# A change to a kernel

A Trainium2 kernel in raw Bass. Each change is traced through the code before it is run; then its result is given, and at the end why.

## The inputs

From the reference program:

~~~python
D_MODEL = 4096
BATCH = 1
SEQ = 256
DEPTH = 1
MLA_HEADS = 16
Q_LORA_RANK = 1024
KV_LORA_RANK = 512
QK_NOPE_DIM = 128
QK_ROPE_DIM = 64
QK_HEAD_DIM = QK_NOPE_DIM + QK_ROPE_DIM
V_HEAD_DIM = 128
MLA_WIDTH = MLA_HEADS * V_HEAD_DIM
ROPE_THETA = 10000.0
Q_BLOCK = 128
DIL_GROUPS = ((128, 1), (512, 4), (2048, 16))
N_DIL_GROUPS = 3
DSWA_HEADS_PER_GROUP = 8
DSWA_HEADS = N_DIL_GROUPS * DSWA_HEADS_PER_GROUP
DSWA_HEAD_DIM = 128
DSWA_QKV_WIDTH = DSWA_HEADS * DSWA_HEAD_DIM
DSWA_WIDTH = DSWA_HEADS_PER_GROUP * DSWA_HEAD_DIM
REL_BUCKETS = 32
REL_MAX_DISTANCE = 1024
DEEPNORM_ALPHA = (2.0 * DEPTH) ** 0.25
DEEPNORM_BETA = (8.0 * DEPTH) ** -0.25
LN_EPS = 1e-5
RMS_EPS = 1e-6
NEG_INF = -1e30
IN_SPLITS = (
    Q_LORA_RANK,
    KV_LORA_RANK + QK_ROPE_DIM,
    DSWA_QKV_WIDTH,
    DSWA_QKV_WIDTH,
    DSWA_QKV_WIDTH,
    MLA_WIDTH,
    DSWA_WIDTH,
    D_MODEL,
    D_MODEL,
)
IN_WIDTH = sum(IN_SPLITS)
DSWA_V_START = IN_OFFSETS[3]
~~~

The reference program's inputs, by name, type and shape:

~~~text
x: float32 [1, 256, 4096]
emb_ln_g: float32 [4096]
emb_ln_b: float32 [4096]
rel_bias: float32 [32, 24]
w_in: float32 [1, 4096, 22080]
q_a_norm_g: float32 [1, 1024]
w_q_b: float32 [1, 1024, 3072]
kv_a_norm_g: float32 [1, 512]
w_kv_b: float32 [1, 512, 4096]
w_o_mla: float32 [1, 2048, 4096]
w_o_dswa: float32 [1, 1024, 4096]
w_out: float32 [1, 4096, 4096]
ln_g: float32 [1, 4096]
ln_b: float32 [1, 4096]
~~~

## The kernel

This version passes the check below. Parts that the changes do not touch are left out, as marked.

~~~python
import numpy as np
from contextlib import ExitStack, contextmanager
import concourse.bass as bass
from concourse import mybir
F32 = mybir.dt.float32
F32R = mybir.dt.float32r
ALU = mybir.AluOpType
ACT = mybir.ActivationFunctionType
AX = mybir.AxisListType
P = 128
D = 4096
SEQ = 256
TT = SEQ // P
Q_RANK, KV_RANK = 1024, 512
# ... lines 15 to 27 left out
COL_DQ = COL_KVA + KV_RANK + ROPE
# ... lines 29 to 34 left out
RES, LEN = TT, P
NDR, NDL = 2 * RES - 1, 2 * LEN - 1
ROWLEN = NDR * NDL
PITCH = 768
CW = 512
RING = 4
XPARTS = D // CW
AHEAD = 3
Z_CUTS = (0, 2, 4, 8, 16, 24, 32)
WARM = 3
KT = D // P
QUAD = CW // HD
UNIT_Q = 2 * QHD
KV_PAIRS, OTHER_PAIRS, GATE_PAIRS = 6, 4, 7
PAIRS = KV_PAIRS + OTHER_PAIRS + GATE_PAIRS
QUADS = KT // 2
BLOCK_COLS = [COL_DK + CW * n for n in range(2 * KV_PAIRS)] + [COL_DQ + 4 * CW, COL_DQ + 5 * CW, COL_GD, COL_GD + CW] \
    + [COL_GM + CW, COL_GM + 2 * CW, COL_GM + 3 * CW, COL_RD + 7 * CW] \
    + [COL_RM + CW * n for n in range(8)] + [COL_RD + CW * n for n in range(1, 7)]
# ... lines 54 to 63 stand in the diff
    return (0, 2)[g] if g < 2 else (g - NQ + 1) % HIS
def hi_user_before(g):
    users = [n for n in range(max(0, g - 2 * HIS), g) if hi_buffer(n) == hi_buffer(g)]
    return users[-1] if users else None
def sevens_before(g):
    return sum(is_seven(n) for n in range(g))
def splits_before(g):
    return g + sevens_before(g)
def pair_loads(p):
    return [(0, 2, BLOCK_COLS[2 * p])] if BLOCK_COLS[2 * p + 1] == BLOCK_COLS[2 * p] + CW else \
        [(i, 1, BLOCK_COLS[2 * p + i]) for i in range(2)]
def quad_arrivals(g):
    return 16 * sum(len(pair_loads(n // QUADS)) for n in range(g % RAWS, g + 1, RAWS))
def first_sums(g):
    return 16 * sum(is_seven(n) for n in range(g % RAWS, g + 1, RAWS))
def gated_pieces(p):
    if p < KV_PAIRS + OTHER_PAIRS - 1:
        return ()
    return (1, 2) if p == KV_PAIRS + OTHER_PAIRS - 1 else (1, 2, 4)
# ... lines 83 to 93 left out
def bucket_table():
# ... lines 95 to 103 left out
    for g, (window, dil) in enumerate(GROUPS):
# ... lines 105 to 111 left out
class Section:
    def __init__(self, name, turns, chunks):
        self.name, self.turns, self.chunks = name, turns, chunks
        self.per_slot, self.per_chunk = sum(c.slots for c in chunks), len(chunks)
def sections():
# ... lines 117 to 121 left out
    half = (KV_RANK + ROPE) // 2
# ... lines 123 to 126 left out
    out = [
        Section("start", None,
                [full(COL_QA, 0, "hT")]
                + [Chunk("in", COL_KVA + half * n, 0, "h", KT // 2, 2, half, s) for n, s in ((0, "qa0"), (1, "kva0"))]
                + [full(COL_QA + CW, 0, "kva1")]),
# ... lines 132 to 144 left out
    for s in out:
        s.slot0, s.chunk0 = slot, chunk
        slot += s.per_slot * (s.turns or 1)
        chunk += s.per_chunk * (s.turns or 1)
        assert s.slot0 % RING == 0 and s.per_slot % RING == 0
        assert s.turns is None or s.per_chunk % 2 == 0
    return out, slot, chunk
SECTIONS, NSLOTS, NCHUNKS = sections()
SEC = {s.name: s for s in SECTIONS}
# ... lines 154 to 162 left out
def slots_of(section):
    n = 0
    for ci, c in enumerate(section.chunks):
        for j in range(c.slots):
            yield c, ci, j, n
            n += 1
class Steps:
    def __init__(self, engine, sem):
        self.engine, self.sem, self.n, self.i, self.per = engine, sem, 0, None, 0
    def enter(self, i, per):
        self.i, self.per, self.base = i, per, self.n
    def leave(self, turns_):
        if self.i is not None:
            assert self.n - self.base == self.per, (self.sem, self.n - self.base)
            self.n = self.base + self.per * turns_
            self.i = None
    def done(self, ins):
        ins.then_inc(self.sem, 1)
        self.n += 1
    def wait(self):
# ... lines 183 to 189 stand in the diff
ROWS = ROWS_LO + 3
def z_piece_of(k):
    return [n for n, end in enumerate(Z_CUTS[1:]) if k < end][0]
def bias_dmas(head):
    return TT if head < QUAD else 1
def bias_arrivals(head):
    return 16 * sum(bias_dmas(n) for n in range(head + 1) if n % 2 == head % 2)
def program(nc, x, emb_g, emb_b, rel_bias, w_in, qa_g, w_qb, kva_g, w_kvb, w_om, w_od, w_out, ln_g, ln_b, out):
    ident_c = nc.inline_tensor(np.eye(P, dtype=np.float32), name="identity_const").ap()
    rope_c = nc.inline_tensor(rope_table(), name="rope_const").ap()
    bucket_c = nc.inline_tensor(bucket_table(), name="bucket_const").ap()
    group_c = nc.inline_tensor(np.repeat(np.eye(NG, dtype=np.float32), GH, axis=1), name="group_const").ap()
# ... lines 202 to 207 stand in the diff
        base = (nc.sbuf_base + 31) // 32 * 32
# ... lines 209 to 218 stand in the diff
        oper_lo = sb("oper_lo", OPER + 32 * K, [P, KT, SEQ], F32R)
        w_raw = sb("w_raw", RINGS, [P, RING, 2 * CW])
        w_hi = sb("w_hi", RINGS + 16 * K, [P, RING, 2 * CW], F32R)
        w_lo = sb("w_lo", RINGS + 32 * K, [P, RING, 2 * CW], F32R)
        x_sb = sb("x_sb", R_A, [P, TT, D])
        am_hi = sb("am_hi", R_A, [P, MLA_HEADS, SEQ], F32R)
        am_lo = sb("am_lo", R_A + 16 * K, [P, MLA_HEADS, SEQ], F32R)
        resid = sb("resid", R_A, [P, TT, D])
        bucket_sb = sb("bucket_sb", R_B, [BUCKETS + NG, ROWLEN])
# ... lines 228 to 242 stand in the diff
        b_hi = sb("b_hi", R_B, [P, GH, SEQ], F32R)
        b_lo = sb("b_lo", R_B + 8 * K, [P, GH, SEQ], F32R)
        ln_g_row = sb("ln_g_row", R_B, [P, D])
        h_val = sb("h_val", R_C, [P, 4, SEQ])
        gm_sb = sb("gm_sb", R_C, [P, TT, MLA_W])
        gm_sig = sb("gm_sig", R_A, [P, 3, TT, CW])
        kva_hi = sb("kva_hi", R_C + 16 * K, [P, KV_RANK // P, SEQ], F32R)
        kva_lo = sb("kva_lo", R_C + 20 * K, [P, KV_RANK // P, SEQ], F32R)
        qa_sb = sb("qa_sb", R_C + 24 * K, [P, TT, Q_RANK])
        q_nope = sb("q_nope", R_C + 24 * K, [P, TT, 2, NOPE])
        q_rope = sb("q_rope", R_C + 26 * K, [P, TT, 2, ROPE])
        v_sb = sb("v_sb", R_C + 27 * K, [P, TT, 2, HD])
        qn_hi = sb("qn_hi", R_C + 29 * K, [P, 2, SEQ], F32R)
        a_sb = sb("a_sb", R_C, [P, TT, CW])
        dv_sb = sb("dv_sb", R_C + 4 * K, [P, TT, CW])
        dqT = sb("dqT", R_C + 8 * K, [P, QUAD, SEQ])
        dkT = sb("dkT", R_C + 12 * K, [P, QUAD, SEQ])
        o_sb = sb("o_sb", R_C + 16 * K, [P, NG, TT, QUAD, HD])
        gate_sb = sb("gate_sb", R_C + 28 * K, [P, TT, CW])
        dk_sb = sb("dk_sb", R_C + 28 * K, [P, TT, CW])
        ln_raw = sb("ln_raw", R_C, [ROWS, D])
        ln_rows_sb = sb("ln_rows_sb", R_C + 16 * K, [ROWS, D], F32R)
        o = SMALL
        ident = sb("ident", o, [P, P])
        rope_sb = sb("rope_sb", o + 512, [P, 2, TT, ROPE])
        kpeT = sb("kpeT", o + 1536, [P, SEQ], F32R)
        NV = 2 * KT + Q_RANK // P + KV_RANK // P
        gains = sb("gains", o + 2560, [P, NV])
        stat = sb("stat", o + 2880, [P, 16])
        pair = sb("pair", o + 3264, [P, TT, 2])
# ... lines 273 to 280 left out
        kva_sb = sb("kva_sb", TAIL + 1024, [P, TT, KV_RANK + ROPE])
# ... lines 282 to 293 left out
        qrope = sb("qrope", R_C + 31 * K, [P, TT, 2, ROPE])
# ... lines 295 to 298 left out
        stage = [sb(f"stage{n}", R_B + (4 + 8 * n) * K, [P, TT, CW]) for n in range(2)]
# ... lines 300 to 306 left out
        acc = [ctx.enter_context(nc.psum_tensor(f"acc{n}", [P, TT, CW], F32)) for n in range(2)]
        BK = [ctx.enter_context(nc.psum_tensor(f"bank{n}", [P, CW], F32)) for n in range(4)]
        bA, bB, bC, bD = BK
        def sem(name):
            return ctx.enter_context(nc.semaphore(name))
        w_loaded = [sem(f"w_loaded{n}") for n in range(RING)]
        w_hi_ready, w_lo_ready, slot_done, acc_free = (sem(n) for n in ("w_hi_ready", "w_lo_ready", "slot_done", "acc_free"))
        x_loaded = [sem(f"x_loaded{n}") for n in range(XPARTS)]
        consts_loaded, bias_in = sem("consts_loaded"), sem("bias_in")
        vector_step, pool_step, sqrt_ready, var_ready = (sem(n) for n in ("vector_step", "pool_step", "sqrt_ready", "var_ready"))
        gains_ps, gains_ready = sem("gains_ps"), sem("gains_ready")
        z_ready, hT_ps, hT_hi, hT_val, hT_lo = (sem(n) for n in ("z_ready", "hT_ps", "hT_hi", "hT_val", "hT_lo"))
        rows_ps, rows_ready, rows_ready2, rows_stored = (sem(n) for n in ("rows_ps", "rows_ready", "rows_ready2", "rows_stored"))
        sumsq_ready, normed, nT_ps, nT_hi, nT_val, nT_lo = (sem(n) for n in ("sumsq_ready", "normed", "nT_ps", "nT_hi", "nT_val", "nT_lo"))
        kpe_roped, kpe_ps, kpe_hi_ready, kpe_lo_ready = (sem(n) for n in ("kpe_roped", "kpe_ps", "kpe_hi_ready", "kpe_lo_ready"))
        gate_sig, gm_loaded, gm_gated = sem("gate_sig"), sem("gm_loaded"), sem("gm_gated")
        (q_evac, q_roped, qnT_ps, qpT_ps, knT_ps, qn_hi_ready, qp_hi_ready, kn_hi_ready, qk_lo_ready, scores, negmax, probs_ready,
         probsT_ps, probsT0, probsT1, o_ps, gated_ready, gT_ps, am_hi_ready, am_lo_ready) = (
            sem(n) for n in ("q_evac", "q_roped", "qnT_ps", "qpT_ps", "knT_ps", "qn_hi_ready", "qp_hi_ready", "kn_hi_ready",
                             "qk_lo_ready", "scores", "negmax", "probs_ready", "probsT_ps", "probsT0", "probsT1", "o_ps",
                             "gated_ready", "gT_ps", "am_hi_ready", "am_lo_ready"))
        (dT_ps, dTA_ready, dTB_ready, dscores, dnegmax, dprobs_ready, dprobsT_ps, dprobsT_ready, do_ps, do_ready,
         mdiff_ready, mexp_ready, mix_ready, bT_ps, b_hi_ready, b_lo_ready) = (
            sem(n) for n in ("dT_ps", "dTA_ready", "dTB_ready", "dscores", "dnegmax", "dprobs_ready", "dprobsT_ps",
                             "dprobsT_ready", "do_ps", "do_ready", "mdiff_ready", "mexp_ready", "mix_ready", "bT_ps",
                             "b_hi_ready", "b_lo_ready"))
        dk_loaded, dv_loaded, dq_loaded, gd_loaded, ym_stored = (
            sem(n) for n in ("dk_loaded", "dv_loaded", "dq_loaded", "gd_loaded", "ym_stored"))
        sig_m_loaded, ym_loaded = ([sem(f"{name}{n}") for n in range(2)] for name in ("sig_m_loaded", "ym_loaded"))
        bias_loaded = [sem(f"bias_loaded{n}") for n in range(2)]
        (r_sig, merged, mT_ps, m_hi, m_lo, h_done, ln_zeroed, ln_raw_loaded, ln_hi, ln_lo,
         last_ps, last_taken, shift_ready, shift_ps, shift_rows_ready, offsets_ps, y_done, stored) = (
            sem(n) for n in ("r_sig", "merged", "mT_ps", "m_hi", "m_lo", "h_done",
# ... lines 340 to 346 stand in the diff
            sem(n) for n in ("t_step", "t_made", "t_hi_ready", "t_lo_ready", "sum_step", "sums_ready", "q_hi_ready", "q_lo_ready",
                             "quad_done", "p1_out", "u_done", "c_done", "c_gated", "blocks_stored", "fourth_stored", "raw_free",
                             "sig_d_loaded"))
        emb_loaded, x_again, ln_g_loaded = ([sem(f"{name}{n}") for n in range(2)] for name in ("emb_loaded", "x_again", "ln_g_loaded"))
        x_rows = x[0].rearrange("(p t) d -> p t d", t=TT)
        out_rows = out[0].rearrange("(p t) d -> p t d", t=TT)
        weights = {"in": w_in[0], "qb": w_qb[0], "kvb": w_kvb[0], "om": w_om[0], "od": w_od[0], "out": w_out[0]}
        left = {"h": (oper_hi, oper_lo), "qa": (qa_hi, qa_lo), "kva": (kva_hi, kva_lo), "am": (am_hi, am_lo),
                "b": (b_hi, b_lo)}
        block = ctx.enter_context(nc.Block())
        def tok(t):
            return slice(t * P, (t + 1) * P)
        def offsets(t, n):
            return (acc[0][:, 0, :], acc[0][:, 1, :], bA[:, :], bB[:, :], bC[:, :], acc[1][:, 0, :], acc[1][:, 1, :])[(t * LAST_BLOCKS + n) % 7]
        def store(engine, t, first, n):
            cols = slice(first * CW, (first + n) * CW)
            engine.wait_ge(y_done, t * LAST_BLOCKS + first + n)
            engine.dma_start(out_rows[:, t, cols], resid[:, t, cols]).then_inc(stored, 16)
        side_banks = [b[:, :] for b in BK]
        acc_banks = [acc[n][:, t, :] for n in range(2) for t in range(TT)]
# ... lines 367 to 370 left out
        def slot_index(section, i, n):
            return at(i, section.per_slot, section.slot0 + n)
        def chunk_index(section, i, ci):
            return at(i, section.per_chunk, section.chunk0 + ci)
        def wait_slot_done(engine, section, i, n):
            engine.wait_ge(slot_done, at(i, section.per_slot, section.slot0 + n + 1))
        def wait_before_rewrite(engine, semaphore, section, i, n):
            if i is not None or section.slot0 + n >= RING:
                engine.wait_ge(semaphore, at(i, section.per_slot, section.slot0 + n - RING + 1))
        def merge_block(i, c):
            return 7 if c.side == "yd_last" else int(c.side[2:])
        def merged_tiles(i, c, j):
            return slice(4 * merge_block(i, c) + 2 * (j - 2), 4 * merge_block(i, c) + 2 * (j - 1))
        def chunk_ahead(si, n):
            s = SECTIONS[si]
            if n < s.per_slot:
                return [c for c, ci, j, m in slots_of(s) if m == n][0]
            if si + 1 == len(SECTIONS) or s.name == "start":
                return None
            c = SECTIONS[si + 1].chunks[0]
            assert s.turns is None or (c.kt, c.width) == (s.chunks[0].kt, s.chunks[0].width)
            return c
        @block.sync
        def _(sp):
            for n in range(XPARTS):
                cols = slice(n * D // XPARTS, (n + 1) * D // XPARTS)
                sp.dma_start(x_sb[:, :, cols], x_rows[:, :, cols]).then_inc(x_loaded[n], 16)
            sp.wait_ge(x_loaded[XPARTS - 4], 16)
            def quad_loads():
                for g in range(NQ):
# ... lines 401 to 410 stand in the diff
                        sp.wait_ge(raw_free, g - RAWS - (g - RAWS) // QUADS)
                    for i, n, col in pair_loads(p):
                        rows = w_in[0][2 * q * P:(2 * q + 2) * P, col:col + n * CW]
                        sp.dma_start(q_raw[g % RAWS].rearrange("p (a i) n -> p a (i n)", a=2)[:, :, i * CW:(i + n) * CW],
                                     rows.rearrange("(a p) n -> p a n", p=P)).then_inc(q_loaded[g % RAWS], 16)
                sp.wait_ge(quad_done, NQ - 2)
            for s in SECTIONS:
                if s.name == "gates":
                    quad_loads()
                with turns(nc, sp, s) as i:
                    first = [c.col if i is None else sp.snap(i * c.per + c.col) for c in s.chunks]
                    bare = [m for c, _, j, m in slots_of(s) if i is not None and j == 0 and c.col == 0]
                    for c, ci, j, n in slots_of(s):
                        if n not in bare:
                            wait_before_rewrite(sp, w_lo_ready, s, i, n + 1 if n + 1 in bare else n)
                        if s.name == "gates" and n == 3:
                            sp.wait_ge(quad_done, NQ - 1)
                        rows = weights[c.w][j * c.kt * P:(j + 1) * c.kt * P]
                        cols = rows[:, bass.ds(first[ci], c.width)]
                        ring = w_raw[:, n % RING, 0:c.kt * c.width].rearrange("p (a n) -> p a n", a=c.kt)
                        sp.dma_start(ring, cols.rearrange("(a p) n -> p a n", p=P)).then_inc(w_loaded[n % RING], 16)
            for piece in LAST_STORES[0::2]:
                store(sp, *piece)
            sp.wait_ge(stored, 16 * len(LAST_STORES))
        @block.tensor
        def _(pe):
            def product(s, i, c, ci, j, n):
                if j == 0 and (i is not None or s.chunk0 + ci >= 2):
                    pe.wait_ge(acc_free, at(i, s.per_chunk, s.chunk0 + ci - 1))
                pe.wait_ge(w_lo_ready, at(i, s.per_slot, s.slot0 + n + 1))
                hi, lo = left[c.left]
                result = acc[(s.chunk0 + ci) % 2]
# ... lines 443 to 452 left out
                ins.then_inc(slot_done, 1)
# ... lines 454 to 457 left out
            def direct_quad(p, q):
                g = p * QUADS + q
                raw_lo, hi = q_low[g % RAWS], q_hi[hi_buffer(g)]
                banks = direct_banks(p)
                pe.wait_ge(q_lo_ready, splits_before(g + 1))
                if q:
# ... lines 464 to 466 left out
                    ins.then_inc(raw_free, 1)
                    for i, t, a in parts:
                        y, k = banks[2 * i + t], 2 * q + a
                        pe.matmul(y, oper_hi[:, k, tok(t)], hi[:, 2 * a + i, :], start=False, stop=False)
                        ins = pe.matmul(y, oper_lo[:, k, tok(t)], hi[:, 2 * a + i, :], start=False, stop=q == QUADS - 1 and a == 1)
# ... lines 472 to 485 left out
            def seven_quad(p, q):
                g, n = p * QUADS + q, SEVEN.index(q)
                raw_lo, hi = q_low[g % RAWS], q_hi[hi_buffer(g)]
                sum_lo = q_sum_low[sevens_before(g) % 2]
                first, last = n == 0, n == len(SEVEN) - 1
                p2, p3, p4, x = direct_banks(p)
                p1, p6, p7, p5 = mixed_banks(p)
                if p == 0 and first:
                    pe.wait_ge(acc_free, 4)
                    pe.wait_ge(t_lo_ready, len(SEVEN))
# ... lines 496 to 499 left out
                four = ((p1, oper_hi[:, k1, tok(0)], oper_lo[:, k1, tok(0)]), (p5, t_hi[:, n, 0, :], t_lo[:, n, 0, :]),
                        (p2, oper_hi[:, k2, tok(0)], oper_lo[:, k2, tok(0)]), (p4, t_hi[:, n, 3, :], t_lo[:, n, 3, :]))
                for m, (y, b_hi_, b_lo_) in enumerate(four):
                    ins = pe.matmul(y, b_hi_, raw_lo[:, m, :], start=m < 2 and first, stop=False)
                ins.then_inc(raw_free, 1)
                for m, (y, b_hi_, b_lo_) in enumerate(four):
# ... lines 506 to 508 left out
                three(p6, t_hi[:, n, 2, :], t_lo[:, n, 2, :], hi[:, 4, :], sum_lo[:, 0, :], first, last)
                three(p7, t_hi[:, n, 1, :], t_lo[:, n, 1, :], hi[:, 5, :], sum_lo[:, 1, :], first, last)
                three(p3, oper_hi[:, k2, tok(1)], oper_lo[:, k2, tok(1)], hi[:, 6, :], sum_lo[:, 2, :], False, False).then_inc(quad_done, 1)
            def column_pairs():
                pe.wait_ge(nT_val, KV_RANK // P)
                pe.wait_ge(kpe_lo_ready, 1)
                for p in range(PAIRS):
                    for q in range(QUADS):
                        if q in SEVEN:
# ... lines 518 to 522 left out
            def last_slots(s, j0):
                for t in range(TT):
                    for j in range(j0, KT // 2):
                        if t == 0:
                            pe.wait_ge(w_lo_ready, s.slot0 + j + 1)
                        for a in range(2):
                            k, y = 2 * j + a, acc[1][:, t, :]
# ... lines 530 to 545 left out
            def first_product(j, c):
# ... lines 547 to 552 left out
                for a in range(2):
                    for t in range(TT):
                        y, k = acc[0][:, t, :], 2 * j + a
# ... lines 556 to 560 left out
                for a in range(2):
                    for t in range(TT):
                        y, k = acc[0][:, t, :], 2 * j + a
                        ins = pe.matmul(y, oper_lo[:, k, tok(t)], wh[a], start=False, stop=k == KT - 1)
                ins.then_inc(slot_done, 1)
# ... lines 566 to 582 left out
            def mla_side(step, unit1, head1, chunks):
                if step == 1:
                    pe.wait_ge(q_roped, unit1)
                    pe.wait_ge(acc_free, chunks)
# ... lines 587 to 630 left out
            def heads_T(g, i, free):
                pe.wait_ge(acc_free, free)
# ... lines 633 to 635 left out
                for n, (src, bank) in enumerate(((dk_sb, bA), (dk_sb, bB), (a_sb, bC), (a_sb, bD))):
# ... lines 637 to 675 left out
            def side(s, i, c, ci, j):
                if c.side == "qa0" and j == 2:
                    bias_rows()
                elif c.side == "kva1":
# ... lines 680 to 685 left out
                    if j == 8:
                        pe.wait_ge(kpe_roped, 1)
                        for t in range(TT):
                            ins = pe.transpose(bC[0:ROPE, tok(t)], kva_sb[:, t, KV_RANK:KV_RANK + ROPE], ident)
                        ins.then_inc(kpe_ps, 1)
                elif c.side == "qa1":
# ... lines 692 to 694 left out
                    if 6 <= j < 10:
                        norm_pair(qa_sb, j - 6, j - 4)
                elif c.side == "gm0" and j == 0:
                    pe.wait_ge(kpe_lo_ready, 1)
                elif c.side in ("mla", "mla_kv", "mla_last"):
                    step = j + 4 if c.side == "mla_kv" else j
                    unit = i if i is not None else MLA_HEADS // 2 - (1 if c.side == "mla_last" else 2)
                    mla_side(step, unit + 1, unit * 2 + 1, unit * 2 + SEC["mla"].chunk0)
# ... lines 703 to 716 left out
                        for t in range(TT):
                            f = 2 * (j - 2) + hh
                            ins = pe.transpose(BK[j - 2][:, hh * SEQ + t * P:hh * SEQ + (t + 1) * P],
                                               ym[merge_block(i, c) % 2][:, t, f * P:(f + 1) * P], ident)
                    ins.then_inc(mT_ps, 1)
            pe.wait_ge(consts_loaded, 80)
            pe.transpose(bD[:, 0:NV], vecs[:, :], ident[0:NV, 0:NV]).then_inc(gains_ps, 1)
            pe.wait_ge(x_loaded[XPARTS - 2], 16)
            for n in range(WARM):
                pe.matmul(bC[:, :], ident[:, :], ident.rearrange("p (a n) -> p a n", a=1).broadcast_to([P, CW // P, P]), start=True, stop=True)
            for s in SECTIONS:
                if s.name == "gates":
                    column_pairs()
                with turns(nc, pe, s) as i:
                    for c, ci, j, n in slots_of(s):
                        if c.side == "hT":
                            if j == 1:
                                pe.wait_ge(gains_ready, 1)
                            first_product(j, c)
# ... lines 736 to 741 stand in the diff
                            pe.wait_ge(b_lo_ready, GH // 2)
                        if s.name == "out0":
                            pe.wait_ge(m_lo, j + 1)
                        if s is SECTIONS[-1] and j >= c.slots - RING:
                            if j == c.slots - RING:
                                last_slots(s, j)
                            continue
                        product(s, i, c, ci, j, n)
                        side(s, i, c, ci, j)
            def shift_to_rows(t):
                pe.wait_ge(shift_ready, t + 1)
                pe.transpose(bD[0:ROWS, tok(t)], shift_cols[:, t, 0:ROWS], ident).then_inc(shift_ps, 1)
            def offset_block(t, n):
                e = t * LAST_BLOCKS + n
                if e == 0:
                    pe.wait_ge(ln_lo, 4)
                pe.wait_ge(shift_rows_ready, t + 1)
                if e in (5, 6):
                    pe.wait_ge(last_taken, e - 4)
# ... lines 761 to 772 left out
        def _(act):
# ... lines 774 to 778 left out
            def split_hi(s, i, c, n):
                act.wait_ge(w_loaded[n % RING], at(i, s.per_slot // RING * 16, ((s.slot0 + n) // RING + 1) * 16))
                wait_before_rewrite(act, slot_done, s, i, n)
# ... lines 782 to 800 left out
            def t_high(n):
                act.wait_ge(t_made, n + 1)
                act.activation(t_hi[:, n, :, :], t_val[:, :, :], ACT.Copy).then_inc(t_hi_ready, 1)
            def quad_high(g):
                r, h = g % RAWS, hi_buffer(g)
                if hi_user_before(g) is not None:
                    act.wait_ge(quad_done, hi_user_before(g) + 1)
                elif g:
                    act.wait_ge(w_lo_ready, SEC["start"].per_slot)
                    act.wait_ge(slot_done, SEC["start"].per_slot - 1)
                if is_seven(g):
# ... lines 812 to 814 left out
                act.activation(q_hi[h][:, 0:4, :], q_raw[r][:, :, :], ACT.Copy).then_inc(q_hi_ready, 1)
                if is_seven(g):
                    act.wait_ge(sums_ready, sevens_before(g) + 1)
                    act.activation(q_hi[h][:, 4:7, :], q_sum[sevens_before(g) % 2][:, :, :], ACT.Copy).then_inc(q_hi_ready, 1)
            def first_product_out(p):
                act.wait_ge(quad_done, p * QUADS + QUADS - 1)
# ... lines 821 to 824 left out
            def gate_pair(p):
                for n in gated_pieces(p):
                    c = {1: c_sb[3], 2: c_sb[2], 4: c_first[:, :, :]}[n]
                    act.wait_ge(c_done, 4 * p + n)
                    act.activation(c, c, ACT.Sigmoid).then_inc(c_gated, 1)
            def column_pairs():
                for g in range(NQ):
                    p, q = g // QUADS, g % QUADS
# ... lines 833 to 838 left out
                act.wait_ge(quad_done, NQ - 1)
                for n in range(AHEAD):
                    split_hi(SEC["gates"], None, SEC["gates"].chunks[0], n)
                gate_pair(PAIRS - 1)
            def norm_val(gain0, b, event):
                act.wait_ge(nT_ps, event + 1)
                for a in range(2):
                    k = 2 * b + a
                    if event >= 2:
                        act.wait_ge(nT_lo, 2 * event + a - 3)
# ... lines 849 to 875 left out
            def att(g, i, j):
                kw = SEQ if g == 0 else P
                if j == 2:
                    for n, (dst, bank) in enumerate(((dkT, bA), (dqT, bC))):
# ... lines 880 to 894 left out
            def side(s, i, c, ci, j, n):
                if (c.side, j) in T_STEPS:
                    t_high(T_STEPS.index((c.side, j)))
# ... lines 898 to 900 left out
                elif c.side == "qa0" and j == 2:
# ... lines 902 to 904 left out
                elif c.side == "kva1":
                    if j == 1:
                        act.wait_ge(acc_free, 3)
                        sums_of_squares(kva_sb, KV_RANK, 0)
# ... lines 909 to 915 left out
                elif c.side == "qa1":
                    if j == 1:
                        act.wait_ge(qa_loaded, 16)
                        sums_of_squares(qa_sb, Q_RANK, 1)
# ... lines 920 to 927 left out
                elif c.side == "gm0" and j == 0:
                    wait_slot_done(act, s, i, n - 1)
                    act.activation(gm_sb[:, :, 0:CW], acc[(s.chunk0 + ci - 1) % 2][:, :, :], ACT.Sigmoid).then_inc(gate_sig, 1)
# ... lines 931 to 950 left out
                elif c.side == "rd0" and j == 0:
                    wait_slot_done(act, s, i, n - 1)
                    act.activation(sig_d, acc[(s.chunk0 + ci - 1) % 2][:, :, :], ACT.Sigmoid).then_inc(r_sig, 1)
# ... lines 954 to 976 left out
            for si, s in enumerate(SECTIONS):
# ... lines 978 to 994 left out
        def _(dve):
            steps = Steps(dve, vector_step)
            def split_lo(s, i, c, n):
                dve.wait_ge(w_hi_ready, at(i, s.per_slot, s.slot0 + n + 1))
                wait_before_rewrite(dve, slot_done, s, i, n)
# ... lines 1000 to 1027 left out
            def evacuate(s, i, n, pieces):
# ... lines 1029 to 1031 left out
                ins.then_inc(acc_free, 1)
            def t_values(n):
                k = 2 * SEVEN[n]
# ... lines 1035 to 1037 left out
                dve.tensor_tensor(h_pair[:, :, :], oper_hi[:, k:k + 2, :].bitcast(F32), oper_lo[:, k:k + 2, :].bitcast(F32),
                                  ALU.add).then_inc(t_step, 1)
                b11, b12, b21, b22 = (h_pair[:, a, tok(t)] for a in range(2) for t in range(TT))
                t1, t3, t2, t4 = (t_val[:, m, :] for m in range(4))
# ... lines 1042 to 1049 left out
            def t_low(n):
                dve.wait_ge(t_hi_ready, n + 1)
                dve.tensor_tensor(t_lo[:, n, :, :], t_val[:, :, :], t_hi[:, n, :, :].bitcast(F32), ALU.subtract).then_inc(t_lo_ready, 1)
            def quad_sums(g):
                r, m = g % RAWS, sevens_before(g)
                raw, out_ = q_raw[r], q_sum[m % 2]
                dve.wait_ge(s1_made[r], first_sums(g))
                if m >= 2:
                    before = [n for n in range(g) if is_seven(n)][-2]
# ... lines 1059 to 1063 left out
            def quad_low(g):
                r, h = g % RAWS, hi_buffer(g)
                dve.wait_ge(q_hi_ready, splits_before(g) + 1)
                if is_seven(g):
                    dve.wait_ge(sums_ready, sevens_before(g) + 1)
                dve.tensor_tensor(q_low[r], q_raw[r], q_hi[h][:, 0:4, :].bitcast(F32), ALU.subtract).then_inc(q_lo_ready, 1)
                if is_seven(g):
# ... lines 1071 to 1073 left out
            def mixed_out(p):
                p1, p6, p7, p5 = mixed_banks(p)
                c0, c1, c2, c3 = c_sb
                dve.wait_ge(p1_out, p + 1)
                dve.tensor_tensor(c1, c0, p6, ALU.add).then_inc(u_done, 1)
                dve.wait_ge(u_done, 4 * p + 1)
                dve.tensor_tensor(c2, c1, p7, ALU.add).then_inc(u_done, 1)
                dve.wait_ge(u_done, 4 * p + 2)
                dve.tensor_tensor(c1, c1, p5, ALU.add).then_inc(u_done, 1)
                dve.tensor_tensor(c3, c2, p5, ALU.add).then_inc(u_done, 1)
            def direct_out(p):
                p2, p3, p4, x = direct_banks(p)
                c0, c1, c2, c3 = c_sb
                dve.wait_ge(quad_done, (p + 1) * QUADS)
                dve.wait_ge(u_done, 4 * (p + 1))
                dve.tensor_tensor(c3, x, c3, ALU.add).then_inc(c_done, 1)
                dve.tensor_tensor(c2, p4, c2, ALU.add).then_inc(c_done, 1)
                dve.tensor_tensor(c0, p2, c0, ALU.add).then_inc(c_done, 1)
                dve.tensor_tensor(c1, p3, c1, ALU.add).then_inc(c_done, 1)
# ... lines 1093 to 1111 stand in the diff
                direct_out(PAIRS - 1)
                split_lo(SEC["gates"], None, SEC["gates"].chunks[0], 2)
            def scale_latent(src, width, event, part):
                if part == 0:
                    dve.wait_ge(sumsq_ready, TT * event)
                    dve.tensor_scalar(stat[:, 0:2], stat[:, 4:6], 1.0 / width, RMS_EPS, ALU.mult, ALU.add).then_inc(var_ready, 1)
                elif part == 1:
                    after_root(event + 1)
                else:
                    for t in range(TT):
                        ins = dve.tensor_scalar(src[:, t, 0:width], src[:, t, 0:width], stat[:, 6 + t:7 + t], None, ALU.mult)
                    ins.then_inc(normed, 1)
            def norm_split(hi, lo, b, event):
                for a in range(2):
                    k, v = 2 * b + a, n_val[:, (2 * event + a) % 4, :]
                    dve.wait_ge(nT_val, 2 * event + a + 1)
                    dve.tensor_copy(hi[:, k, :], v).then_inc(nT_hi, 1)
                    dve.wait_ge(nT_hi, 2 * event + a + 1)
                    dve.tensor_tensor(lo[:, k, :], v, hi[:, k, :].bitcast(F32), ALU.subtract).then_inc(nT_lo, 1)
            def silu(dst, src, sigmoids):
                dve.wait_ge(gate_sig, sigmoids)
                dve.tensor_tensor(dst, dst, src, ALU.mult).then_inc(acc_free, 1)
# ... lines 1134 to 1171 left out
            def evacuate_q(s, i, n):
                wait_slot_done(dve, s, i, n - 1)
                a = acc[SEC["unit0"].chunk0 % 2][:, :, 0:UNIT_Q].rearrange("p t (h d) -> p t h d", h=2)
                unit1 = at(i, 1, {"unit0": 1, "mla": 2, "mla7": 8}[s.name])
                dve.tensor_copy(q_nope, a[:, :, :, 0:NOPE])
                dve.tensor_copy(q_rope, a[:, :, :, NOPE:QHD]).then_inc(acc_free, 1)
            def evacuate_kv(s, i, n):
                wait_slot_done(dve, s, i, n - 1)
                a = acc[(SEC["unit0"].chunk0 + 1) % 2][:, :, :].rearrange("p t (h x d) -> p t h x d", h=2, x=2)
# ... lines 1181 to 1183 left out
                ins.then_inc(acc_free, 1)
            def att(g, s, i, j):
                kw = SEQ if g == 0 else P
                if j == 2:
                    for n, (dst, bank) in enumerate(((dkT, bB), (dqT, bD))):
# ... lines 1189 to 1216 left out
            def side(s, i, c, ci, j, n):
                prev = acc[(s.chunk0 + ci - 1) % 2]
                free1 = chunk_index(s, i, ci)
                if (c.side, j) in T_STEPS:
                    t_values(T_STEPS.index((c.side, j)))
                if (c.side, j - 1) in T_STEPS:
                    t_low(T_STEPS.index((c.side, j - 1)))
# ... lines 1224 to 1228 left out
                elif c.side == "kva0":
                    half = (KV_RANK + ROPE) // 2
                    if j == 0:
                        evacuate(s, i, n, [(kva_sb[:, :, 0:half], prev[:, :, 0:half])])
                elif c.side == "kva1":
                    half = (KV_RANK + ROPE) // 2
                    if j == 0:
                        evacuate(s, i, n, [(kva_sb[:, :, half:2 * half], prev[:, :, 0:half])])
                    if j in (3, 4, 5):
                        scale_latent(kva_sb, KV_RANK, 1, j - 3)
                    if j in (6, 7):
                        norm_split(kva_hi, kva_lo, j - 6, j - 6)
# ... lines 1241 to 1244 left out
                elif c.side == "qa0":
                    if j == 0:
                        evacuate(s, i, n, [(qa_sb[:, :, 0:CW], prev[:, :, :])])
# ... lines 1248 to 1251 left out
                elif c.side == "qa1":
                    if j in (3, 4, 5):
                        scale_latent(qa_sb, Q_RANK, 2, j - 3)
# ... lines 1255 to 1291 left out
                elif c.side == "rd0" and j == 0:
                    dve.wait_ge(r_sig, 1)
                    dve.sem_inc(acc_free, 1)
                elif c.side[:2] == "yd":
                    if j == 0:
# ... lines 1297 to 1301 left out
                        dve.tensor_tensor(sig_d, prev[:, :, :], sig_d, ALU.mult).then_inc(acc_free, 1)
                        dve.wait_ge(ym_loaded[block % 2], 16 * (block // 2 + 1))
                        dve.wait_ge(acc_free, free1)
# ... lines 1305 to 1343 left out
            def residual(s, i, n, block0, prev):
                dve.wait_ge(slot_done, at(i, s.per_slot, s.slot0 + n))
                blocks = SEC["out"].per_chunk
# ... lines 1347 to 1349 left out
                dve.scalar_tensor_tensor(out=y, in0=y, scalar=ALPHA, in1=prev[:, :, :], op0=ALU.mult,
                                         op1=ALU.add).then_inc(acc_free, 1)
                dve.wait_ge(acc_free, at(i, blocks, SEC["out0"].chunk0 + block0 + 1))
# ... lines 1353 to 1361 left out
            def gated_out(s, i, n, m, prev):
                wait_slot_done(dve, s, i, n - 1)
                dve.wait_ge(sig_m_loaded[m % 2], at(i, 32, 16 * (m // 2 + 1)))
                dve.tensor_tensor(stage[m % 2], prev[:, :, :], stage[m % 2], ALU.mult).then_inc(acc_free, 1)
# ... lines 1366 to 1433 left out
            for si, s in enumerate(SECTIONS):
# ... lines 1435 to 1444 left out
            def last_stats(t):
# ... lines 1446 to 1450 left out
                dve.scalar_tensor_tensor(out=y, in0=y, scalar=ALPHA, in1=acc[1][:, t, :], op0=ALU.mult,
# ... lines 1452 to 1499 left out
        def _(pool):
# ... lines 1501 to 1525 left out
                    off = ROWLEN - 1 - ((n - t) * NDL + 2 * (LEN - 1))
                    src = bass.AP(tensor=bias_rows_d.tensor, offset=first + off, ap=[[1, P], [NDL, n], [1, P]])
                    pool.dma_start(dst, src).then_inc(bias_loaded[b], 16)
            pool.wait_ge(rows_ready, 1)
            pool.wait_ge(rows_ready2, 1)
            pool.wait_ge(bias_in, 64)
            pool.dma_start(bias_rows_d[:, 0:ROWLEN], rowsb[:, 0:ROWLEN]).then_inc(rows_stored, 16)
            pool.wait_ge(normed, 1)
            rotate(kva_sb[:, :, KV_RANK:KV_RANK + ROPE], ropet, kpe_roped, None)
            def first_sum(g):
                raw = q_raw[g % RAWS]
                pool.wait_ge(q_loaded[g % RAWS], quad_arrivals(g))
                p, q = g // QUADS, g % QUADS
                below = w_in[0][(2 * q + 1) * P:(2 * q + 2) * P, BLOCK_COLS[2 * p + 1]:BLOCK_COLS[2 * p + 1] + CW]
                pool.dma_start(raw[:, 1, :], below, accum_op=ALU.add).then_inc(s1_made[g % RAWS], 16)
            def store_pair(p):
                dst = blocks_d[2 * p:2 * p + 2].rearrange("i p t n -> p i t n")
                for n, (piece, c) in enumerate(((dst[:, 1, 1, :], c_sb[3]), (dst[:, 1, 0, :], c_sb[2]), (dst[:, 0, :, :], c_first[:, :, :]))):
                    if (1, 2, 4)[n] in gated_pieces(p):
                        pool.wait_ge(c_gated, gated_before(p) + n + 1)
# ... lines 1546 to 1562 stand in the diff
            pool.wait_ge(quad_done, NQ)
            for k in range(3):
                pool.dma_start(gm_sb[:, :, (k + 1) * CW:(k + 2) * CW], blocks_d[GM_BLOCK + k]).then_inc(gm_loaded, 16)
            pool.wait_ge(rows_stored, 16)
            shape = [P, TT, 2, ROPE]
            for n, (turns_, chunks0) in enumerate(((None, SEC["unit0"].chunk0 + 1), (6, SEC["mla"].chunk0 + 1), (None, SEC["mla7"].chunk0 + 1))):
                def one(i):
                    pool.wait_ge(acc_free, at(i, 2, chunks0))
                    rotate(q_rope, qrope, q_roped, shape)
                if turns_ is None:
                    one(None)
                else:
                    with pool.Fori(0, turns_) as i:
                        steps.enter(i, POOL_STEPS["mla"])
                        one(i)
                    steps.leave(turns_)
            pool.wait_ge(am_lo_ready, MLA_HEADS // 2)
            def load_sig_m(n):
                if n < D // CW:
                    pool.dma_start(stage[n % 2][:, :, :], blocks_d[RM_BLOCK + n]).then_inc(sig_m_loaded[n % 2], 16)
            def store_gated(n):
                pool.wait_ge(acc_free, SEC["dswa"].chunk0 + SEC["dswa"].per_chunk * (n // 4) + n % 4 + 2)
# ... lines 1585 to 1590 left out
            for u, (quad, g) in enumerate(units):
# ... lines 1592 to 1627 left out
            first = SEC["out0"].slot0
# ... lines 1629 to 1632 left out
            for n in range(D // CW):
                cols = slice(n * CW, (n + 1) * CW)
                pool.wait_ge(slot_done, first + (KT // 2) * n)
# ... lines 1636 to 1638 left out
                for row, vec in enumerate((emb_g, emb_b)):
                    pool.dma_start(emb_rows[n % 2][:, row, :], vec[cols].rearrange("(a n) -> a n", a=1).broadcast_to([P, CW])
                                   ).then_inc(emb_loaded[n % 2], 16)
                pool.wait_ge(slot_done, first + (KT // 2) * n + 3)
                pool.dma_start(ln_g_row[:, cols], ln_g[0:1, cols].broadcast_to([P, CW])).then_inc(ln_g_loaded[n % 2], 16)
                if n == 2:
                    pool.wait_ge(ln_zeroed, 1)
                    for at_ in (0, ROWS_LO):
                        pool.dma_start(ln_raw[at_:at_ + 2, :], ln_g[0:1, :].broadcast_to([2, D])).then_inc(ln_raw_loaded, 16)
                        pool.dma_start(ln_raw[at_ + 2:at_ + 3, :], ln_b[0:1, :]).then_inc(ln_raw_loaded, 16)
def kernel(x, emb_ln_g, emb_ln_b, rel_bias, w_in, q_a_norm_g, w_q_b, kv_a_norm_g, w_kv_b, w_o_mla, w_o_dswa, w_out,
# ... lines 1650 to 1657 left out
    for name, value in given.items():
        a = np.ascontiguousarray(value)
        arrays[f"in_{name}"] = a
        args.append(nc.dram_tensor(f"in_{name}", a.shape, mybir.dt.from_np(a.dtype), kind="ExternalInput").ap())
    out = nc.dram_tensor("out_h", (1, SEQ, D), F32, kind="ExternalOutput").ap()
    program(nc, *args, out)
    return run(nc, [arrays], core_ids=[0]).results[0]["out_h"]
~~~

## The check

Each version is built for the chip and then run in the instruction-level simulator with its race detector on. The run must end, and the outputs must be finite and agree with the reference within bounds. A version can fail by a data race, a semaphore race, a deadlock, NaN or inf, wrong values, a read of memory that it has not written, or a refusal by the build. The simulator fills memory that was never written with NaN and refuses most reads of bytes that still belong to an earlier tile.

## Change 1, to the kernel above

~~~diff
--- before.py
+++ after.py
@@ -54,10 +54,10 @@
 K_BLOCK, V_BLOCK, DQ_BLOCK, GD_BLOCK, GM_BLOCK, RM_BLOCK = 0, KV_PAIRS, 2 * KV_PAIRS, 2 * KV_PAIRS + 2, 2 * KV_PAIRS + 4, 2 * KV_PAIRS + 8
 RD_BLOCKS = [None] + [RM_BLOCK + 7 + n for n in range(1, 7)] + [GM_BLOCK + 3]
 QUADS = KT // 2
-SEVEN = (2, 4, 5, 7, 9, 11, 13, 14)
+SEVEN = (2, 4, 5, 6, 8, 9, 10, 12, 13, 14)
 NQ = PAIRS * QUADS
 RAWS, HIS = 6, 3
-QA_RAW = RAWS - 1
+KVA_RAW, QA_RAW = 2, RAWS - 1
 def is_seven(g):
     return g % QUADS in SEVEN
 def hi_buffer(g):
@@ -183,7 +183,7 @@
         self.engine.wait_ge(self.sem, at(self.i, self.per, self.n))
 VECTOR_STEPS = {"mla": 3, "dswa": 37, "out": 8}
 POOL_STEPS = {"mla": 2}
-T_STEPS = (("qa0", 5), ("qa0", 8), ("qa0", 11), ("qa0", 14), ("kva0", 4), ("kva0", 8), ("kva0", 12), ("kva1", 12))
+T_STEPS = (("qa0", 5), ("qa0", 8), ("qa0", 11), ("qa0", 14), ("kva0", 3), ("kva0", 6), ("kva0", 9), ("kva0", 12), ("kva1", 10), ("kva1", 13))
 LAST_BLOCKS = D // CW
 LAST_STORES = tuple((t, first, n) for t in range(TT) for first, n in ((0, 1), (1, 2), (3, 2), (5, 2), (7, 1)))
 ROWS_LO = 32
@@ -202,6 +202,7 @@
     blocks_d = nc.dram_tensor("pair_blocks", (2 * PAIRS, P, TT, CW), F32).ap()
     gated_mla_d = nc.dram_tensor("gated_mla", (D // CW, P, TT, CW), F32).ap()
     qa_d = nc.dram_tensor("latent_queries", (P, TT, Q_RANK), F32).ap()
+    kva_d = nc.dram_tensor("latent_keys", (P, 2, KV_RANK // P, SEQ), F32).ap()
     bias_rows_d = nc.dram_tensor("bias_rows", (NG * GH, PITCH), F32).ap()
     with ExitStack() as ctx:
         K = 1024
@@ -209,10 +210,9 @@
         OPER = base
         RINGS = OPER + 64 * K
         R_A = RINGS + 48 * K
-        R_B = R_A + 36 * K
+        R_B = R_A + 44 * K
         R_C = R_B + 16 * K
-        R_D = R_C + 32 * K
-        SMALL = R_D + 8 * K
+        SMALL = R_C + 32 * K
         def sb(name, at_, shape, dt=F32):
             return nc.alloc_sbuf_tensor_at(name, shape, dt, offset=at_).ap()
         oper_hi = sb("oper_hi", OPER, [P, KT, SEQ], F32R)
@@ -228,15 +228,15 @@
         rowsb = sb("rowsb", R_B + 4 * K, [NG * GH, PITCH])
         relb = sb("relb", R_B + 8 * K, [BUCKETS + NG, NG * GH])
         t_hi = sb("t_hi", R_A, [P, len(SEVEN), 4, P], F32R)
-        t_lo = sb("t_lo", R_A + 16 * K, [P, len(SEVEN), 4, P], F32R)
-        h_pair = sb("h_pair", R_A + 32 * K, [P, 2, SEQ])
-        t_val = sb("t_val", R_A + 34 * K, [P, 4, P])
-        q_raw = [sb(f"q_raw{n}", at_, [P, 4, CW]) for n, at_ in enumerate((R_B, R_B + 8 * K, RINGS + 32 * K, RINGS + 40 * K, R_D, R_C + 24 * K))]
-        q_low = [sb(f"q_low{n}", at_, [P, 4, CW], F32R) for n, at_ in enumerate((R_B, R_B + 8 * K, RINGS + 32 * K, RINGS + 40 * K, R_D, R_C + 24 * K))]
+        t_lo = sb("t_lo", R_A + 2 * len(SEVEN) * K, [P, len(SEVEN), 4, P], F32R)
+        h_pair = sb("h_pair", R_A + 4 * len(SEVEN) * K, [P, 2, SEQ])
+        t_val = sb("t_val", R_A + (4 * len(SEVEN) + 2) * K, [P, 4, P])
+        q_raw = [sb(f"q_raw{n}", at_, [P, 4, CW]) for n, at_ in enumerate((R_B, R_B + 8 * K, R_C + 16 * K, RINGS + 32 * K, RINGS + 40 * K, R_C + 24 * K))]
+        q_low = [sb(f"q_low{n}", at_, [P, 4, CW], F32R) for n, at_ in enumerate((R_B, R_B + 8 * K, R_C + 16 * K, RINGS + 32 * K, RINGS + 40 * K, R_C + 24 * K))]
         q_hi = [sb(f"q_hi{n}", at_, [P, 7, CW], F32R) for n, at_ in enumerate((R_C, RINGS, RINGS + 14 * K))]
         q_sum = [sb(f"q_sum{n}", SMALL + 3328 + n * 6 * K, [P, 3, CW]) for n in range(2)]
         q_sum_low = [sb(f"q_sum_low{n}", SMALL + 3328 + n * 6 * K, [P, 3, CW], F32R) for n in range(2)]
-        c_first = sb("c_first", R_A + 32 * K, [P, 2, CW])
+        c_first = sb("c_first", R_A + 4 * len(SEVEN) * K, [P, 2, CW])
         c_sb = [c_first[:, 0, :], c_first[:, 1, :], sb("c_third", R_C + 14 * K, [P, CW]), sb("c_fourth", RINGS + 28 * K, [P, CW])]
         qa_hi = sb("qa_hi", R_B, [P, Q_RANK // P, SEQ], F32R)
         qa_lo = sb("qa_lo", R_B + 8 * K, [P, Q_RANK // P, SEQ], F32R)
@@ -340,7 +340,7 @@
                              "ln_zeroed", "ln_raw_loaded", "ln_hi", "ln_lo", "last_ps", "last_taken", "shift_ready", "shift_ps",
                              "shift_rows_ready", "offsets_ps", "y_done", "stored"))
         q_loaded = [sem(f"q_loaded{n}") for n in range(RAWS)]
-        qa_stored, qa_loaded = sem("qa_stored"), sem("qa_loaded")
+        qa_stored, qa_loaded, kva_stored, kva_loaded = (sem(n) for n in ("qa_stored", "qa_loaded", "kva_stored", "kva_loaded"))
         s1_made = [sem(f"s1_made{n}") for n in range(RAWS)]
         (t_step, t_made, t_hi_ready, t_lo_ready, sum_step, sums_ready, q_hi_ready, q_lo_ready, quad_done, p1_out, u_done, c_done,
          c_gated, blocks_stored, fourth_stored, raw_free, sig_d_loaded) = (
@@ -401,10 +401,12 @@
                     p, q = g // QUADS, g % QUADS
                     if g == 0:
                         sp.wait_ge(rows_stored, 16)
-                    elif g in (2, 3):
-                        sp.wait_ge(slot_done, SEC["start"].per_slot - (2 if g == 2 else 0))
+                    elif g == KVA_RAW:
+                        sp.wait_ge(kva_stored, 32)
+                    elif g in (3, 4):
+                        sp.wait_ge(slot_done, SEC["start"].per_slot - (2 if g == 3 else 0))
                     elif g == QA_RAW:
-                        sp.wait_ge(qa_stored, 16)
+                        sp.wait_ge(qa_stored, 32)
                     elif g >= RAWS and (g - RAWS) % QUADS == 0:
                         sp.wait_ge(quad_done, g - RAWS + 1)
                     elif g >= RAWS:
@@ -736,6 +738,7 @@
                             continue
                         if s.name == "unit0" and j == 0:
                             pe.wait_ge(nT_lo, (Q_RANK + KV_RANK) // P)
+                            pe.wait_ge(kva_loaded, 32)
                         if c.left == "am" and j == 0:
                             pe.wait_ge(am_lo_ready, MLA_HEADS // 2)
                         if c.left == "b" and j == 0:
@@ -1093,19 +1096,19 @@
             def column_pairs():
                 for g in range(NQ):
                     p, q = g // QUADS, g % QUADS
-                    sums_late = p > 0 and q == SEVEN[0] + 1
+                    sums_late = q == SEVEN[0] + 1 if p else q == 1
                     if g + 1 < NQ and is_seven(g + 1) and not sums_late:
                         quad_sums(g + 1)
                     if p and q == 2:
                         direct_out(p - 1)
                     quad_low(g)
-                    if sums_late:
+                    if g == 1:
+                        dve.wait_ge(slot_done, SEC["start"].per_slot)
+                        dve.tensor_copy(qa_sb[:, :, CW:2 * CW], acc[1][:, :, :]).then_inc(acc_free, 1)
+                    if sums_late and is_seven(g + 1):
                         quad_sums(g + 1)
                     if p and q == 0:
                         mixed_out(p - 1)
-                    if g == 1:
-                        dve.wait_ge(slot_done, SEC["start"].per_slot)
-                        dve.tensor_copy(qa_sb[:, :, CW:2 * CW], acc[1][:, :, :]).then_inc(acc_free, 1)
                 mixed_out(PAIRS - 1)
                 for n in range(2):
                     split_lo(SEC["gates"], None, SEC["gates"].chunks[0], n)
@@ -1546,17 +1549,27 @@
                     else:
                         pool.wait_ge(c_done, 4 * p + (1, 2, 4)[n])
                     pool.dma_start(piece, c).then_inc(blocks_stored if n else fourth_stored, 16)
+            pool.wait_ge(acc_free, 1)
+            pool.dma_start(qa_d[:, :, 0:CW], qa_sb[:, :, 0:CW]).then_inc(qa_stored, 16)
+            pool.wait_ge(nT_lo, KV_RANK // P)
+            pool.dma_start(kva_d[:, 0, :, :], kva_hi[:, :, :].bitcast(F32)).then_inc(kva_stored, 16)
+            pool.dma_start(kva_d[:, 1, :, :], kva_lo[:, :, :].bitcast(F32)).then_inc(kva_stored, 16)
             for g in range(NQ):
                 if is_seven(g):
                     first_sum(g)
                 if g == SEVEN[0]:
                     pool.wait_ge(acc_free, 4)
-                    pool.dma_start(qa_d[:, :, :], qa_sb[:, :, :]).then_inc(qa_stored, 16)
+                    pool.dma_start(qa_d[:, :, CW:2 * CW], qa_sb[:, :, CW:2 * CW]).then_inc(qa_stored, 16)
                 if g >= QUADS and g % QUADS == SEVEN[4]:
                     store_pair(g // QUADS - 1)
-            last_user = NQ - 1 - (NQ - 1 - QA_RAW) % RAWS
-            pool.wait_ge(raw_free, last_user - last_user // QUADS)
-            pool.dma_start(qa_sb[:, :, :], qa_d[:, :, :]).then_inc(qa_loaded, 16)
+            for buffer in (KVA_RAW, QA_RAW):
+                last_user = NQ - 1 - (NQ - 1 - buffer) % RAWS
+                pool.wait_ge(raw_free, last_user - last_user // QUADS)
+                if buffer == QA_RAW:
+                    pool.dma_start(qa_sb[:, :, :], qa_d[:, :, :]).then_inc(qa_loaded, 16)
+                else:
+                    pool.dma_start(kva_hi[:, :, :].bitcast(F32), kva_d[:, 0, :, :]).then_inc(kva_loaded, 16)
+                    pool.dma_start(kva_lo[:, :, :].bitcast(F32), kva_d[:, 1, :, :]).then_inc(kva_loaded, 16)
             store_pair(PAIRS - 1)
             pool.wait_ge(fourth_stored, 16 * PAIRS)
             pool.wait_ge(blocks_stored, 32 * PAIRS)
~~~

### Trace

1. The diff in order:
 - `SEVEN` goes from 8 quads to 10, adding the runs 4,5,6 / 8,9,10 / 12,13,14. `KVA_RAW = 2` is added.
 - `T_STEPS` goes from 8 entries to 10.
 - DRAM gains `kva_d`.
 - `R_B` moves up 8 KiB and `R_D` goes.
 - `t_lo`, `h_pair`, `t_val` and `c_first` are placed by `len(SEVEN)`.
 - `q_raw[2]` moves onto `R_C + 16 * K`. The two ring buffers become indices 3 and 4.
 - Semaphores `kva_stored` and `kva_loaded` are added.
 - SP waits for g = 2 to 5 are renumbered.
 - PE waits `kva_loaded` in unit0.
 - DVE orders `quad_sums(2)` after the `qa_sb` copy.
 - Pool stores qa in halves, stores kva, and reloads both.

2. Space. `t_hi` is 10·4·128·4 = 20 KiB at R_A+0, and `t_lo` is 20 KiB at +20. `h_pair` takes 2 KiB at +40 and `t_val` 2 KiB at +42, ending at 44 KiB. `c_first` is 4 KiB at +40. `SMALL` was R_A+36+16+32+8 = 92 KiB and is now 44+16+32 = 92 KiB, so the total is unchanged and the regions do not overlap. No printed line still names `R_D`.

3. Is `c_first` written while `t_val` is still read? ACT's `first_product_out(0)` waits `quad_done` 15. PE's quad 2 first waits `t_lo_ready` at `len(SEVEN)` = 10, which follows the last `t_low`, so the reads are over.

4. T steps: ten entries for ten quads. The gaps are at least three slots, and each `t_low` falls at the next j (the last at kva1 14, and a chunk has 16 slots). `t_val` is therefore subtracted before the next `t_values` in DVE order. The fills of `oper_hi`/`oper_lo` end with the hT chunk, ahead of qa0 5. The waits inside `t_values` are left out.

5. `q_raw[2]` is 8 KiB at R_C+16, exactly over `kva_hi` (4 KiB) and `kva_lo` (4 KiB). Could the load for g = 2 overwrite live latents? Pool waits `nT_lo` at 4. `norm_split` increments that twice in each of kva1 j=6 and 7, and each increment follows its `nT_hi`. Both DMAs then add 16 to `kva_stored`, and SP waits for 32. The Trainium skill's DMA page says only the full increment means data landed; 32 is the full sum of both. PE's start chunks use left "h" or fill it, not "kva".

6. Reload. Last user of buffer 2: 271 − 269%6 = 266, and the wait is 266 − 16 = 250. `raw_free` omits q = 0 quads, so through quad 266 (17 such quads) the count is 267 − 17 = 250, which matches. PE reads `raw_lo` before that increment, and DVE's in-place write precedes it through `q_lo_ready`. Buffer 5: last user 269, wait 253. Reading `kva_d` follows its store, because g = 2 could not load before `kva_stored` 32. PE's `kva_loaded` 32 precedes unit0's product.

7. Operand legality of the reload. The DMA copies F32 to F32 through a bitcast of `kva_hi` or `kva_lo` on the SBUF side, so no cast arises, and the stored bits were already produced by F32R writes. Would the builder object that an F32R matmul operand comes from a DMA view? The Trainium skill does not say; no printed line shows such a refusal.

8. qa halves. The first half is stored after `acc_free` 1, which `evacuate` of `qa_sb[:, :, 0:CW]` gives at qa0 j=0. The second is stored after `acc_free` 4, from the copy of `acc[1]` at g = 1. SP at g = 5 waits `qa_stored` 32, so both halves must land. The two accesses to `qa_sb` touch disjoint columns.

9. Start-up cycle? Pool's new waits need only start-section work. `first_sum(2)` needs `q_loaded[2]`, hence `kva_stored`. It comes before Pool's `acc_free` 4 wait. DVE at g = 1 does `quad_low(1)`, the copy (`acc_free` 4), then `quad_sums(2)`. PE's seven quad 2 waits `acc_free` 4. No link leads back, so start-up proceeds.

10. Ring buffers. g = 3 waits `slot_done` at per_slot − 2 for w_lo slots 0,1; g = 4 waits per_slot for slots 2,3: same bytes as before, one index later. At the end, `split_lo` 0,1 writes the bytes of `q_raw[3]`, whose last user is 267; `mixed_out(16)` has already waited on `p1_out`, meaning `quad_done` 271. Slot 2 lies on `q_raw[4]`, last user 268, after `direct_out(16)` waits for 272.

11. Three sevens in a row. At g = 5 DVE calls `quad_sums(6)`: m = 3, and `before[-2]` is 4. Quad 4 had both its splits issued at iteration 4, so PE can finish it. For 10 the predecessor is 8, and for 14 it is 12: same shape. In the next pair `quad_sums` of q = 2 looks back to q = 13. The two `q_sum` buffers alternate properly.

12. `sums_late`. For p = 0 it holds at q = 1 and quad 2 is seven. For p > 0 it holds at q = 3 and quad 4 is seven. At p = 0, q = 3 the early branch takes `quad_sums(4)`. Every seven is summed exactly once.

13. Pool's `store_pair` moves from q = 9 to q = 8 because `SEVEN[4]` is now 8. `direct_out(p-1)` is at DVE q = 2, so `c_done` comes first. The `c_gated` wait needs ACT's `gate_pair` before `quad_high` of q = 9, which now needs Pool's later `first_sum`. The placement of `gate_pair` is in left-out lines, so nothing is charged here.

14. Banks and sums. Quad 0 is direct and starts p2, p3, p4, x; quad 2 is the first seven and starts p1, p5, p6, p7. The last seven is still q = 14, so `quad_done` p·16+15 still covers the mixed banks. `seven_quad` indexes `t_hi[:, n]` up to 9, within the ten made. Two more seven-product quads add only a little rounding.

15. Weighing. The riskiest access is q = 2's load over `kva_hi`/`kva_lo` and its reload, closed by `sp.wait_ge(kva_stored, 32)`, by `raw_free` 250 and by `pe.wait_ge(kva_loaded, 32)`. Remaining doubt lies in the unseen ACT order around `gate_pair` and the bitcast DMA into F32R operands. The forecast is that the version passes.

Verdict before the run: it passes the check (chance of passing: 77 in 100).

### Result

The version passed the check. It also gave the right result on a Trainium2 chip.

## Why change 1 passed

A near version read memory that it had not written, or went out of bounds:

~~~text
RuntimeError: Attempt to read data for sbuf tensor kva_both_97 (id: 54) accessed memory that's potentially conflicting with
  - kva_hi_95 (line 217, 
~~~

From that version to this one:

~~~diff
--- before.py
+++ after.py
@@ -249,5 +249,4 @@
         kva_hi = sb("kva_hi", R_C + 16 * K, [P, KV_RANK // P, SEQ], F32R)
         kva_lo = sb("kva_lo", R_C + 20 * K, [P, KV_RANK // P, SEQ], F32R)
-        kva_both = sb("kva_both", R_C + 16 * K, [P, 2, KV_RANK // P, SEQ])
         qa_sb = sb("qa_sb", R_C + 24 * K, [P, TT, Q_RANK])
         q_nope = sb("q_nope", R_C + 24 * K, [P, TT, 2, NOPE])
@@ -404,5 +403,5 @@
                         sp.wait_ge(rows_stored, 16)
                     elif g == KVA_RAW:
-                        sp.wait_ge(kva_stored, 16)
+                        sp.wait_ge(kva_stored, 32)
                     elif g in (3, 4):
                         sp.wait_ge(slot_done, SEC["start"].per_slot - (2 if g == 3 else 0))
@@ -740,5 +739,5 @@
                         if s.name == "unit0" and j == 0:
                             pe.wait_ge(nT_lo, (Q_RANK + KV_RANK) // P)
-                            pe.wait_ge(kva_loaded, 16)
+                            pe.wait_ge(kva_loaded, 32)
                         if c.left == "am" and j == 0:
                             pe.wait_ge(am_lo_ready, MLA_HEADS // 2)
@@ -1554,5 +1553,6 @@
             pool.dma_start(qa_d[:, :, 0:CW], qa_sb[:, :, 0:CW]).then_inc(qa_stored, 16)
             pool.wait_ge(nT_lo, KV_RANK // P)
-            pool.dma_start(kva_d[:, :, :, :], kva_both[:, :, :, :]).then_inc(kva_stored, 16)
+            pool.dma_start(kva_d[:, 0, :, :], kva_hi[:, :, :].bitcast(F32)).then_inc(kva_stored, 16)
+            pool.dma_start(kva_d[:, 1, :, :], kva_lo[:, :, :].bitcast(F32)).then_inc(kva_stored, 16)
             for g in range(NQ):
                 if is_seven(g):
@@ -1569,5 +1569,6 @@
                     pool.dma_start(qa_sb[:, :, :], qa_d[:, :, :]).then_inc(qa_loaded, 16)
                 else:
-                    pool.dma_start(kva_both[:, :, :, :], kva_d[:, :, :, :]).then_inc(kva_loaded, 16)
+                    pool.dma_start(kva_hi[:, :, :].bitcast(F32), kva_d[:, 0, :, :]).then_inc(kva_loaded, 16)
+                    pool.dma_start(kva_lo[:, :, :].bitcast(F32), kva_d[:, 1, :, :]).then_inc(kva_loaded, 16)
             store_pair(PAIRS - 1)
             pool.wait_ge(fourth_stored, 16 * PAIRS)
~~~

The place most likely to break is the latents' trip through DRAM. `q_raw[2]` now lies on `R_C + 16 * K`, the bytes of `kva_hi` and `kva_lo`.

**Out.** Pool waits `nT_lo` at `KV_RANK // P` = 4, which follows the last `norm_split` write to `kva_hi` and `kva_lo`. It then stores each half under the name that DVE wrote: `kva_hi[:, :, :].bitcast(F32)` and `kva_lo[:, :, :].bitcast(F32)`. SP loads quad 2 only after `sp.wait_ge(kva_stored, 32)`.

**Back.** Pool waits `raw_free` at 250, the release of quad 266. It reloads through the same two names, and PE waits `kva_loaded` at 32. The Trainium skill's DMA page says only the full increment means the data has landed, and two DMAs of 16 make 32.

**The near version.** It kept the order but moved both halves through a third tensor, `kva_both`, at the same offset. The message refuses a read of `kva_both` because it conflicts with `kva_hi`; the only line that reads `kva_both` is the store into `kva_d`. The deciding rule comes from the check and its message: most reads, this DMA's among them, must use the tensor that owns the bytes, and equal addresses do not suffice. A `bitcast` of `kva_hi` stays within that tensor. The near version on a chip: not run.

The trace in hindsight. Steps 5 and 6 cover the order, which the near version shared, so they do not tell the two apart: store after `nT_lo` 4, load after `kva_stored` 32, reload after `raw_free` 250, PE after `kva_loaded` 32; all recount correctly. Step 7 looked at the bitcasts only for dtype and never asked under which tensor's name the bytes are read, which is where the near version failed. The pass settles its doubt about `bitcast(F32)` DMAs on F32R tensors, and step 13's doubt about `gate_pair`, whose placement is left out. Steps 4 and 13 leaned on left-out lines and said so.

To carry over. When a change spills SBUF bytes to DRAM and reloads them, check that the copy reads each part through the tensor that wrote it (a bitcast view passed here) rather than a new tensor laid over the same offset. Check too that each waiter counts the full 16 of every DMA.
